# A change to a kernel

A Trainium2 kernel in Tile for eight cores. Each change is traced through the code before it is run; then its result is given, and at the end why.

## The inputs

From the reference program:

~~~python
D_MODEL = 1024
BATCH = 1
SEQ = 512
DEPTH = 1
CONV_GROUPS = 8
ATTN_HEADS = 8
HEAD_DIM = D_MODEL // (CONV_GROUPS + ATTN_HEADS)
CONV_WIDTH = CONV_GROUPS * HEAD_DIM
ATTN_WIDTH = ATTN_HEADS * HEAD_DIM
MIX_WIDTH = CONV_WIDTH + ATTN_WIDTH
IN_WIDTH = 3 * CONV_WIDTH + 3 * ATTN_WIDTH
CONV_K = 3
MOBA_BLOCK = 256
MOBA_TOPK = 3
ATTN_Q_CHUNK = 64
PEER_HEADS = 8
PEER_NKEYS = 128
PEER_N_EXPERTS = PEER_NKEYS * PEER_NKEYS
PEER_DKEY = 256
PEER_TOPK = 16
PEER_TOKEN_CHUNK = 128
NORM_EPS = 1e-6
NEG_INF = -1e30
kernel_name = "hybrid_conv_moba_peer_block"
_drawn_inputs = setup_float32
def setup_float32(seed: int = 0) -> dict:
    key = jax.random.key(0)
    ks = jax.random.split(key, 16)
    D = D_MODEL
    def nrm(k, shape, scale):
        return jax.random.normal(k, shape, jnp.float32) * scale
    return {
        "x": nrm(ks[0], (BATCH, SEQ, D), 1.0),
        "c": nrm(ks[1], (BATCH, D), 1.0),
        "ada_w": nrm(ks[2], (DEPTH, D, 6 * D), 0.5 * D ** -0.5),
        "ada_b": nrm(ks[3], (DEPTH, 6 * D), 0.02),
        "mix_pre_gain": 1.0 + nrm(ks[4], (DEPTH, D), 0.02),
        "mix_post_gain": 1.0 + nrm(ks[5], (DEPTH, D), 0.02),
        "w_in": nrm(ks[6], (DEPTH, D, IN_WIDTH), D ** -0.5),
        "conv_w": nrm(ks[7], (DEPTH, CONV_K, CONV_WIDTH), CONV_K ** -0.5),
        "group_gain": 1.0 + nrm(ks[8], (DEPTH, MIX_WIDTH), 0.02),
        "w_out": nrm(ks[9], (DEPTH, MIX_WIDTH, D), MIX_WIDTH ** -0.5),
        "ffn_pre_gain": 1.0 + nrm(ks[10], (DEPTH, D), 0.02),
        "ffn_post_gain": 1.0 + nrm(ks[11], (DEPTH, D), 0.02),
        "peer_wq": nrm(ks[12], (DEPTH, D, PEER_HEADS * PEER_DKEY), D ** -0.5),
        "peer_keys": nrm(ks[13], (DEPTH, PEER_HEADS, 2, PEER_NKEYS, PEER_DKEY // 2), (PEER_DKEY // 2) ** -0.5),
        "peer_u": nrm(ks[14], (DEPTH, PEER_N_EXPERTS, D), D ** -0.5),
        "peer_v": nrm(ks[15], (DEPTH, PEER_N_EXPERTS, D), D ** -0.5),
    }
def setup_float32(seed=0):
    import zlib
    import numpy as np
    out = dict(_drawn_inputs(seed))
    spreads = {}
    factors = {}
    for name, (base, spread) in spreads.items():
        noise = np.random.default_rng([zlib.crc32(name.encode()), seed]).standard_normal(out[name].shape)
        drawn = base * np.exp(spread * noise) if base else spread * noise
        out[name] = __import__('jax').numpy.asarray(drawn.astype(out[name].dtype))
    for name, factor in factors.items():
        out[name] = (out[name] * factor).astype(out[name].dtype)
    return out
def setup_inputs():
    return {k: jnp.asarray(v).astype(jnp.bfloat16) for k, v in setup_float32(0).items()}
~~~

## The kernel

This version passes the check below. Lines that stand in the diff are not repeated here, as marked.

~~~python
import numpy as np
import ml_dtypes
from concourse import mybir
import concourse.bass as bass
FP = mybir.dt.float32
BF = mybir.dt.bfloat16
FR = mybir.dt.float32r
U32 = mybir.dt.uint32
AF = mybir.ActivationFunctionType
ALU = mybir.AluOpType
AX = mybir.AxisListType
GRP = [list(range(8))]
EPS = 1e-6
ALL = ("core_a", "core_b", "hbm")
def input_shard_spec():
    return {
        "peer_wq": (None, None, ALL),
        "peer_keys": (None, ALL, None, None, None),
        "peer_u": (None, ALL, None),
        "peer_v": (None, ALL, None),
    }
def _consts():
    p = np.arange(128)
    ident = np.eye(128)
    mask = np.where(p[None, :] <= p[:, None], 0.0, -1e30)
    blk = (p[:, None] // 64 == p[None, :] // 64).astype(np.float64)
    selb = np.zeros((128, 8, 128))
    for b in range(8):
        for m in range(128):
            j, bb = m // 8, m % 8
            if bb == b:
                selb[np.arange(8) * 16 + j, b, m] = 1.0
    same = (p[:, None] // 8 == p[None, :] // 8).astype(np.float64)
    return np.concatenate([ident, mask, blk, same, selb.reshape(128, 1024)], axis=1).astype(ml_dtypes.bfloat16)
def kernel(tc, ins, outs):
    nc = tc.nc
    V, S, T, P, D = nc.vector, nc.scalar, nc.tensor, nc.gpsimd, nc.sync
    pid = nc.partition_id()
    PE, ACT, DVE = mybir.EngineType.PE, mybir.EngineType.Activation, mybir.EngineType.DVE
    def cc(stream, out, in_, **kw):
        with tc.collective(replica_groups=GRP, shared_outs=[out], sems=1, stream=stream) as c:
            (recv,) = c.sems
            inc = c.remote_dma_broadcast_einops(out, in_, remote_sem=recv, **kw)
            c.wait_inc(recv, inc, acquire=[out])
    def gate(dma, on):
        tc.add_manual_dep(
            dma.ins, on.ins.name,
            mybir.DependencyInfo(mybir.DependencyClass.Sync, mybir.DependencyReason.DATA), reason="load order",
        )
    psp = tc.psum_pool(name="psum", bufs=6)
    ps = psp.__enter__()
    def bank(shape, dt=FP):
        return ps.tile(shape, dt, name="bank", tag="b")
    def ubank(shape, dt=FP):
        return ps.tile(shape, dt, name="ubank", tag="u", bufs=2)
    keepc = tc.sbuf_pool(name="keep", bufs=1)
    kp = keepc.__enter__()
    cst = kp.tile([128, 3 * 128 + 1024], BF, name="cst")
    ident = kp.tile([128, 128], BF, name="ident")
    mask = cst[:, 0:128]
    selb = cst[:, 384:1408].rearrange("p (b m) -> p b m", b=8)
    identf = kp.tile([128, 128], FP, name="identf")
    blkr = kp.tile([128, 128], FR, name="blkr")
    onesr = kp.tile([128, 128], FR, name="onesr")
    samef = kp.tile([128, 128], FP, name="samef")
    io = kp.tile([128, 128, 16], BF, name="io")
    sel = kp.tile([128, 16], BF, name="sel")
    uv = [kp.tile([128, 2, 1024], BF, name=f"u{i}", tag=f"uv{i}") for i in range(8)]
    uT = kp.tile([128, 8, 2048], BF, name="uT", tag="uT")
    Wk = kp.tile([128, 8, 256], FR, name="Wk")
# ... lines 71 to 78 stand in the diff
    epsb = kp.tile([128, 1], FP, name="epsb")
    etile = kp.tile([128, 32], FP, name="etile")
    ctab = nc.inline_tensor(_consts(), name="ctab")
# ... lines 82 to 94 stand in the diff
    V.memset(onesr[:].bitcast(FP), 1.0)
    wadav = ins["ada_w"][0].rearrange("(k p) n -> p k n", p=128)
    wa = mx.tile([128, 8, 256], BF, name="wa")
    D.dma_start(out=wa[:], in_=wadav[:, :, bass.ds(pid * 256, 256)])
    x = mx.tile([128, 4, 1024], BF, name="x")
    for t in range(4):
# ... lines 101 to 135 stand in the diff
    P.dma_start(out=vb[16:24, :], in_=rows(ins["ffn_post_gain"][0]))
    gg2 = ins["group_gain"][0].rearrange("(h r p) -> h r p", h=2, r=8)
    for h in range(2):
# ... lines 139 to 146 stand in the diff
            T.transpose(up[:, k, :], uv[i // 2][:, i % 2, k * 128 : (k + 1) * 128], ident[:])
        for h, e in enumerate(engs):
# ... lines 149 to 164 stand in the diff
    def matvec(w, nb, name):
        mps = ubank([128, nb, 2])
        for i in range(nb):
            for k in range(8):
                T.matmul(mps[:, i, :], w[:, k, i * 128 : (i + 1) * 128], sc[:, k, :], start=(k == 0), stop=(k == 7))
# ... lines 170 to 205 stand in the diff
            V.tensor_scalar(hT[:, k, :], tps[k][:], a1[:, k : k + 1], sh1[:, k : k + 1], op0=ALU.mult, op1=ALU.add)
        else:
            S.activation(hT[:, k, :], tps[k][:], AF.Identity, scale=a1[:, k : k + 1], bias=sh1[:, k : k + 1])
    pt = [bank([128, 512]) for _ in range(3)]
    def proj(m, k):
        w = 128 if m < 2 else 64
        T.matmul(
            pt[m][0:w, :], wi[:, k, 2 * m : 2 * m + w // 64, :].rearrange("p a n -> p (a n)"), hT[:, k, :],
            start=(k == 0), stop=(k == 7),
        )
    for k in range(8):
        proj(0, k)
        proj(1, k)
    qs = mx.tile([128, 512], BF, name="qs")
    ks = mx.tile([128, 512], BF, name="ks")
# ... lines 221 to 374 stand in the diff
        for k in range(8):
            T.transpose(wp[:, k * 128 : (k + 1) * 128], wq[:, k, s * 128 : (s + 1) * 128], ident[:])
        S.copy(wqT[:, s, :], wp[:])
    kT = mx.tile([128, 2, 128], BF, name="kT")
    kps = ubank([128, 2, 128], BF)
    for s in range(2):
        T.transpose(kps[:, s, :], keys[:, s, :], ident[:])
    V.tensor_copy(kT[:], kps[:])
    for k2 in range(4):
        wkp = bank([128, 2, 256])
        for kk in range(2):
            k = k2 * 2 + kk
            for s in range(2):
                T.matmul(
                    wkp[:, kk, s * 128 : (s + 1) * 128], wqT[:, s, k * 128 : (k + 1) * 128], kT[:, s, :],
# ... lines 390 to 499 stand in the diff
        S.copy(rgp[:].rearrange("p a r k -> p r a k"), rg8[:].rearrange("p r (a k) -> p r a k", a=6))
# ... lines 501 to 507 stand in the diff
        bigs[q] = big
        brd = lambda f: rT[:, q, f, :][:, None, :].to_broadcast([128, 128, 16])
        V.tensor_tensor(big[:, 0], io[:], brd(0), op=ALU.is_equal)
        V.tensor_tensor(big[:, 0], big[:, 0], brd(2), op=ALU.mult)
        V.tensor_tensor(big[:, 1], io[:], brd(1), op=ALU.is_equal)
    grs = {}
    def gmat(q):
        big = bigs[q]
        for j4 in range(4):
            gps = ubank([128, 4, 128])
            for jj in range(4):
# ... lines 519 to 525 stand in the diff
        V.tensor_tensor(
            bigs[q][:, 3].rearrange("p (i r) j -> p i r j", r=8),
            ge[:].rearrange("p i (r m) -> p i r m", r=8)[:, :, :, q * 16 : (q + 1) * 16],
            grs[q][:].rearrange("p r (i j) -> p i r j", i=16), op=ALU.mult,
        )
    yrs = {}
    tail = []
    def ymat(q):
        W = bigs[q][:, 3].rearrange("p (i r) j -> p i (r j)", r=8)
        ysd = tail[0][:, 0, q, :]
        for h in range(2):
            yp = bank([128, 512])
            for i in range(16):
# ... lines 539 to 545 stand in the diff
    outv = outs[0][0].rearrange("(r q j) (b n) -> q (j b) r n", r=8, q=4, b=8)
    def store(q):
        fps = bank([128, 128])
        for b in range(8):
            T.matmul(fps[:], selb[:, b, :], yrs[q][:, b * 128 : (b + 1) * 128], start=(b == 0), stop=(b == 7))
        fq = fx.tile([128, 128], FP, name="fq", bufs=2)
        f2 = fx.tile([128, 1], FP, name="f2", bufs=2)
        S.activation(fq[:], fps[:], AF.Square, accum_out=f2[:])
        tps_ = bank([128, 1])
        T.matmul(tps_[:], samef[:], f2[:], start=True, stop=True)
        r = fx.tile([128, 1], FP, name="fr", bufs=2)
        S.activation(r[:], tps_[:], AF.Ln, scale=1.0 / 1024, bias=epsb[:])
        S.activation(r[:], r[:], AF.Exp, scale=-0.5)
        V.scalar_tensor_tensor(fq[:], fps[:], r[:], gp2n[:], op0=ALU.mult, op1=ALU.mult)
        oq = fx.tile([128, 128], BF, name="oq", bufs=2)
        V.tensor_tensor(oq[:], fq[:], x1n[:, q, :], op=ALU.add)
        og = tail[0][:, 2, q, :].rearrange("p (r n) -> p r n", r=8)
# ... lines 563 to 584 stand in the diff
    xp = bank([128, 4, 128])
# ... lines 586 to 620 stand in the diff
    ymat(3)
    store(2)
    store(3)
    ms.__exit__(None, None, None)
    ffnc.__exit__(None, None, None)
    keepc.__exit__(None, None, None)
    psp.__exit__(None, None, None)
~~~

## The check

Each version is built for the chip and then run in the instruction-level simulator with its race detector on. The run must end, and the outputs must be finite and agree with the reference within bounds. A version can fail by a data race, a semaphore race, a deadlock, NaN or inf, wrong values, a read of memory that it has not written, or a refusal by the build. The simulator fills memory that was never written with NaN and refuses most reads of bytes that still belong to an earlier tile. Tile gives a tile its slot at its first write; tiles of one tag take their slots in the order in which the code first writes them, while other ready work may be reordered; a deadlock over slots is found when the kernel is built.

## Change 1, to the kernel above

~~~diff
--- before.py
+++ after.py
@@ -71,8 +71,10 @@
     x1n = kp.tile([128, 4, 128], FP, name="x1n")
     gp2n = kp.tile([128, 128], FP, name="gp2n")
     x1 = kp.tile([128, 8, 64], FP, name="x1")
-    h2f = kp.tile([128, 2, 8, 32], FP, name="h2f")
     h2b = kp.tile([128, 8, 64], BF, name="h2b")
+    h2l = kp.tile([128, 8, 64], BF, name="h2l")
+    h2bg = kp.tile([128, 8, 8, 64], BF, name="h2bg")
+    h2lg = kp.tile([128, 8, 8, 64], BF, name="h2lg", tag="hg0")
     gp2 = kp.tile([128, 8], FP, name="gp2")
     g2x = kp.tile([128, 16, 8], FP, name="g2x")
     x1x = kp.tile([128, 4, 16, 8], FP, name="x1x")
@@ -82,13 +84,16 @@
     mixc = tc.sbuf_pool(name="mix", bufs=1)
     mx = mixc.__enter__()
     S.preload_act_table_set("natural_log_exp_and_others")
-    va = mx.tile([64, 128], BF, name="va")
+    ms = tc.manual_schedule(engines={PE, ACT, DVE, mybir.EngineType.SP})
+    ms.__enter__()
+    vc = mx.tile([8, 128], BF, name="vc")
+    va = mx.tile([56, 128], BF, name="va")
     vb = mx.tile([64, 128], BF, name="vb")
     rows = lambda ap: ap.rearrange("(a b) -> a b", b=128)
-    S.dma_start(out=ident[:], in_=ctab[:, 0:128])
-    S.dma_start(out=va[0:8, :], in_=rows(ins["c"][0]))
-    S.dma_start(out=va[8:16, :], in_=rows(ins["mix_pre_gain"][0]))
-    S.dma_start(out=va[16:64, :], in_=rows(ins["ada_b"][0]))
+    D.dma_start(out=vc[:], in_=rows(ins["c"][0]))
+    D.dma_start(out=ident[:], in_=ctab[:, 0:128])
+    S.dma_start(out=va[0:8, :], in_=rows(ins["mix_pre_gain"][0]))
+    S.dma_start(out=va[8:56, :], in_=rows(ins["ada_b"][0]))
     V.memset(vb[:], 0.0)
     V.memset(epsb[:], EPS)
     V.memset(etile[:], float(np.e))
@@ -101,35 +106,32 @@
         D.dma_start(out=x[:, t, :], in_=ins["x"][0, t * 128 : (t + 1) * 128, :])
     wi = mx.tile([128, 8, 6, 64], BF, name="wi")
     winv = ins["w_in"][0].rearrange("(k p) (s r n) -> p k s r n", p=128, s=6, r=8)
-    wid = []
-    for slot, s in enumerate((1, 3, 2, 4, 5, 0)):
-        slot = (0, 1, 2, 3, 5, 4)[slot]
-        wid.append(
-            D.dma_start(
-                out=wi[:, :, slot, :], in_=winv[:, :, s, bass.ds(pid, 1), :].rearrange("p k o n -> p k (o n)")
-            )
-        )
+    for slot, s in ((0, 1), (1, 3), (2, 2), (3, 4), (5, 5), (4, 0)):
+        D.dma_start(out=wi[:, :, slot, :], in_=winv[:, :, s, bass.ds(pid, 1), :].rearrange("p k o n -> p k (o n)"))
+    bulk = []
+    def load(out, in_, on=None):
+        d = D.dma_start(out=out, in_=in_)
+        if len(bulk) > 1:
+            gate(d, bulk[-2])
+        if on is not None:
+            gate(d, on)
+        bulk.append(d)
     wb = mx.tile([128, 8, 512], BF, name="wb")
     for h in range(2):
-        D.dma_start(out=wb[:, :, h * 256 : (h + 1) * 256], in_=wadav[:, :, bass.ds(pid * 512 + (2048 + h * 256), 256)])
-    xo = mx.tile([64, 1024], BF, name="xo")
-    D.dma_start(out=xo[:], in_=ins["x"][0, bass.ds(pid * 64, 64), :])
-    wq = mx.tile([128, 8, 256], BF, name="wq")
-    D.dma_start(out=wq[:], in_=ins["peer_wq"][0].rearrange("(k p) n -> p k n", p=128))
-    keys = mx.tile([128, 2, 128], BF, name="keys")
-    D.dma_start(out=keys[:], in_=ins["peer_keys"][0, 0].rearrange("s n k -> n s k"))
+        load(wb[:, :, h * 256 : (h + 1) * 256], wadav[:, :, bass.ds(pid * 512 + (2048 + h * 256), 256)])
     uview = ins["peer_u"][0].rearrange("(i p) d -> p i d", p=128)
     vview = ins["peer_v"][0].rearrange("(i p) d -> p i d", p=128)
+    xo = mx.tile([64, 1024], BF, name="xo")
+    load(xo[:], ins["x"][0, bass.ds(pid * 64, 64), :])
     wo = mx.tile([128, 8, 1024], BF, name="wo")
     wov = ins["w_out"][0].rearrange("(h r p) d -> h p r d", h=2, r=8)
-    ud = [None] * 8
-    for i in range(2):
-        ud[i] = D.dma_start(out=uv[i][:], in_=uview[:, 2 * i : 2 * i + 2, :])
-    for h in range(2):
-        for g in range(2):
-            D.dma_start(out=wo[h * 64 : (h + 1) * 64, g * 4 : g * 4 + 4, :], in_=wov[h, :, g * 4 : g * 4 + 4, :])
-    for i in range(2, 8):
-        ud[i] = D.dma_start(out=uv[i][:], in_=uview[:, 2 * i : 2 * i + 2, :])
+    load(uv[0][:], uview[:, 0:2, :])
+    for g in range(2):
+        for h in range(2):
+            load(wo[h * 64 : (h + 1) * 64, g * 4 : g * 4 + 4, :], wov[h, :, g * 4 : g * 4 + 4, :])
+    load(uv[1][:], uview[:, 2:4, :])
+    wq = mx.tile([128, 8, 256], BF, name="wq")
+    keys = mx.tile([128, 2, 128], BF, name="keys")
     P.dma_start(out=cst[:], in_=ctab[:, 128:1536])
     P.dma_start(out=vb[0:8, :], in_=rows(ins["mix_post_gain"][0]))
     P.dma_start(out=vb[8:16, :], in_=rows(ins["ffn_pre_gain"][0]))
@@ -139,8 +141,6 @@
         P.dma_start(out=vb[24:32, h * 64 : (h + 1) * 64], in_=gg2[h])
     P.dma_start(out=vb[32:56, 0:64], in_=ins["conv_w"][0].rearrange("k (r p) -> (k r) p", r=8))
     P.iota(io[:], pattern=[[1, 128], [0, 16]], base=0, channel_multiplier=0, allow_small_or_imprecise_dtypes=True)
-    ms = tc.manual_schedule(engines={PE, ACT, DVE})
-    ms.__enter__()
     def ut(i, engs):
         up = ubank([128, 8, 128], BF)
         for k in range(8):
@@ -149,16 +149,13 @@
             n = 8 // len(engs)
             f = V.tensor_copy if e == "v" else S.copy
             f(uT[:, h * n : (h + 1) * n, i * 128 : (i + 1) * 128], up[:, h * n : (h + 1) * n, :])
-    V.tensor_copy(identf[:], ident[:])
-    vps = ubank([128, 64], BF)
-    T.transpose(vps[:], va[:], ident[0:64, 0:64])
-    vT = mx.tile([128, 64], FP, name="vT")
-    V.tensor_copy(vT[:], vps[:])
+    cps0 = ubank([128, 8], BF)
+    T.transpose(cps0[:], vc[:], ident[0:8, 0:8])
     sg = mx.tile([128, 8], FP, name="sg")
-    S.activation(sg[:], vT[:, 0:8], AF.Exp, scale=-1.0)
+    S.activation(sg[:], cps0[:], AF.Exp, scale=-1.0)
     V.tensor_scalar_add(sg[:], sg[:], 1.0)
     V.reciprocal(sg[:], sg[:])
-    V.tensor_mul(sg[:], sg[:], vT[:, 0:8])
+    V.tensor_mul(sg[:], cps0[:], sg[:])
     sc = mx.tile([128, 8, 2], BF, name="sc")
     V.tensor_copy(sc[:, :, 0], sg[:])
     V.tensor_sub(sc[:, :, 1], sg[:], sc[:, :, 0])
@@ -170,36 +167,61 @@
         mown = mx.tile([128, nb], FP, name=name)
         return mown, V.tensor_reduce(mown[:], mps[:], axis=AX.X, op=ALU.add)
     m1o, m1i = matvec(wa, 2, "m1o")
-    for d in wid[:1]:
-        gate(d, m1i)
     mod1 = mx.tile([128, 16], FP, name="mod1")
     mod2 = mx.tile([128, 32], FP, name="mod2")
     cc("m", mod1[:].rearrange("p (r i) -> p r i", r=8), m1o[:], repeat="R p i -> S p R i")
-    ss = mx.tile([128, 4], FP, name="ss")
+    vps = ubank([128, 56], BF)
+    T.transpose(vps[:], va[:], ident[0:56, 0:56])
+    vT = mx.tile([128, 56], FP, name="vT")
+    V.tensor_copy(vT[:], vps[:])
+    ss = mx.tile([128, 5], FP, name="ss")
     rs = mx.tile([128, 4], FP, name="rs")
-    xn = [mx.tile([128, 1024], FP, name=f"xn{t}") for t in range(4)]
     junk = mx.tile([128, 2, 1024], BF, name="junk", tag="jw")
-    for t in range(4):
-        if t % 2 == 0:
-            S.activation(junk[:, 0], x[:, t, :], AF.Square, accum_out=ss[:, t : t + 1])
-        else:
-            V.scalar_tensor_tensor(
-                junk[:, 1], x[:, t, :], 1.0, x[:, t, :], op0=ALU.mult, op1=ALU.mult, accum_out=ss[:, t : t + 1]
-            )
+    xd = mx.tile([128, 4, 2, 128], BF, name="xd")
+    def square_a(t, c, o):
+        S.activation(junk[:, 0, c], x[:, t, c], AF.Square, accum_out=ss[:, o : o + 1])
+    def square_v(t, c, o):
+        V.scalar_tensor_tensor(
+            junk[:, 1, c], x[:, t, c], 1.0, x[:, t, c], op0=ALU.mult, op1=ALU.mult, accum_out=ss[:, o : o + 1]
+        )
+    tps = [bank([128, 512]) for _ in range(6)] + [ubank([128, 512]) for _ in range(2)]
+    def xscale(t):
         S.activation(rs[:, t : t + 1], ss[:, t : t + 1], AF.Ln, scale=1.0 / 1024, bias=epsb[:])
         S.activation(rs[:, t : t + 1], rs[:, t : t + 1], AF.Exp, scale=-0.5)
-        V.tensor_scalar_mul(xn[t][:], x[:, t, :], rs[:, t : t + 1])
-    V.tensor_add(mod1[:], mod1[:], vT[:, 16:32])
+    def xdiag(t):
+        r_ = rs[:, t : t + 1]
+        V.tensor_scalar_mul(xd[:, t, 0], ident[:], r_)
+        V.scalar_tensor_tensor(xd[:, t, 1], ident[:], r_, xd[:, t, 0], op0=ALU.mult, op1=ALU.subtract)
+    def xtr(t, k):
+        for h in range(2):
+            T.matmul(
+                tps[k][:, t * 128 : (t + 1) * 128], x[:, t, k * 128 : (k + 1) * 128], xd[:, t, h],
+                start=(h == 0), stop=(h == 1),
+            )
+    full, lo_, hi_ = slice(0, 1024), slice(0, 512), slice(512, 1024)
+    square_a(0, full, 0)
+    square_v(1, full, 1)
+    xscale(0)
+    xdiag(0)
+    xscale(1)
+    square_a(2, full, 2)
+    xdiag(1)
+    square_v(3, hi_, 4)
+    xscale(2)
+    square_a(3, lo_, 3)
+    xdiag(2)
+    V.tensor_add(ss[:, 3:4], ss[:, 3:4], ss[:, 4:5])
+    xscale(3)
+    xdiag(3)
+    V.tensor_add(mod1[:], mod1[:], vT[:, 8:24])
     sh1 = mod1[:, 0:8]
     a1 = mx.tile([128, 8], FP, name="a1")
-    V.scalar_tensor_tensor(a1[:], mod1[:, 8:16], 1.0, vT[:, 8:16], op0=ALU.add, op1=ALU.mult)
-    tps = [bank([128, 512]) for _ in range(6)] + [ubank([128, 512]) for _ in range(2)]
-    for t in range(4):
-        for k in range(6):
-            T.transpose(tps[k][:, t * 128 : (t + 1) * 128], xn[t][:, k * 128 : (k + 1) * 128], identf[:])
-    for k in range(6, 8):
-        for t in range(4):
-            T.transpose(tps[k][:, t * 128 : (t + 1) * 128], xn[t][:, k * 128 : (k + 1) * 128], identf[:])
+    V.scalar_tensor_tensor(a1[:], mod1[:, 8:16], 1.0, vT[:, 0:8], op0=ALU.add, op1=ALU.mult)
+    for t in range(3):
+        for k in range(8):
+            xtr(t, k)
+    for k in range(8):
+        xtr(3, k)
     hT = mx.tile([128, 8, 512], BF, name="hT")
     for k in range(8):
         if k % 2 == 0:
@@ -221,154 +243,209 @@
     vs = mx.tile([128, 4, 64], BF, name="vs")
     gcs = mx.tile([64, 512], FP, name="gcs")
     gbs = mx.tile([64, 512], FP, name="gbs")
-    S.copy(qs[64:128, :], pt[0][64:128, :])
+    S.activation(qs[64:128, :], pt[0][64:128, :], AF.Copy, scale=0.125)
     V.tensor_copy(ks[64:128, :], pt[1][64:128, :])
+    S.copy(gcs[:], pt[0][0:64, :])
     vp = bank([128, 4, 64])
     for t in range(4):
         for k in range(8):
             T.matmul(vp[:, t, :], hT[:, k, t * 128 : (t + 1) * 128], wi[:, k, 5, :], start=(k == 0), stop=(k == 7))
-    V.tensor_copy(blkr[:], cst[:, 128:256])
-    V.tensor_copy(samef[:], cst[:, 256:384])
+    P.tensor_copy(blkr[:], cst[:, 128:256])
+    P.tensor_copy(samef[:], cst[:, 256:384])
+    V.tensor_copy(identf[:], ident[:])
     V.tensor_copy(sel[:], ident[:, bass.ds(pid * 16, 16)])
     vps2 = ubank([128, 64], BF)
     T.transpose(vps2[:], vb[:], ident[0:64, 0:64])
     vT2 = mx.tile([128, 64], FP, name="vT2")
-    V.tensor_copy(vT2[:], vps2[:])
     ggo = mx.tile([128, 1], FP, name="ggo")
-    V.tensor_copy(ggo[:], vT2[:, bass.ds(pid + 24, 1)])
     dcw = mx.tile([64, 3, 64], FR, name="dcw")
     cwo = mx.tile([64, 3], FP, name="cwo")
-    for k in range(3):
-        V.tensor_copy(cwo[:, k : k + 1], vT2[0:64, bass.ds(pid + 32 + k * 8, 1)])
-    for k in range(3):
-        V.tensor_scalar_mul(dcw[:, k, :], ident[0:64, 0:64], cwo[:, k : k + 1])
-    sps_ = []
-    for i in range(4):
+    sps_ = {}
+    for i in (3, 2, 1, 0):
         n = (i + 1) * 128
         sp = bank([128, 512])
-        T.matmul(sp[:, 0:n], qs[64:128, i * 128 : n], ks[64:128, 0:n], start=True, stop=True)
-        sps_.append(sp)
+        T.matmul(sp[:, 0:n], qs[64:128, i * 128 : n], ks[64:128, 0:n], start=True, stop=False)
+        T.matmul(sp[:, i * 128 : n], ident[:], mask, start=False, stop=True)
+        sps_[i] = sp
     for k in range(8):
         proj(2, k)
-    S.copy(gcs[:], pt[0][0:64, :])
     u = mx.tile([64, 514], FR, name="uconv")
     V.memset(u[:, 0:2].bitcast(FP), 0.0)
-    nbs, zs, pes, dgs, pts, ptp = [], [], [], [], [], []
+    nbs, zs, pes, dgs, pts = {}, {}, {}, {}, {}
     def smax(i):
         n = (i + 1) * 128
-        sp = sps_[i]
-        V.tensor_add(sp[:, i * 128 : n], sp[:, i * 128 : n], mask)
         nb = mx.tile([128, 1], FP, name=f"nb{i}")
-        V.tensor_reduce(nb[:], sp[:, 0:n], axis=AX.X, op=ALU.max)
-        V.tensor_scalar_mul(nb[:], nb[:], -0.125)
+        V.tensor_reduce(nb[:], sps_[i][:, 0:n], axis=AX.X, op=ALU.max, negate=True)
+        nbs[i] = nb
+    def sexp(i):
+        n = (i + 1) * 128
         pe = mx.tile([128, 512], BF, name=f"pe{i}")
         z = mx.tile([128, 1], FP, name=f"z{i}")
-        S.activation(pe[:, 0:n], sp[:, 0:n], AF.Exp, scale=0.125, bias=nb[:], accum_out=z[:])
-        zs.append(z)
-        pes.append(pe)
+        S.activation(pe[:, 0:n], sps_[i][:, 0:n], AF.Exp, bias=nbs[i][:], accum_out=z[:])
+        zs[i] = z
+        pes[i] = pe
     def sdiag(i):
+        dg = mx.tile([128, 128], BF, name=f"dg{i}")
         V.reciprocal(zs[i][:], zs[i][:])
-        dg = mx.tile([128, 128], BF, name=f"dg{i}")
         V.tensor_scalar_mul(dg[:], ident[:], zs[i][:])
-        dgs.append(dg)
-    def spt(i, eng):
-        n = (i + 1) * 128
+        dgs[i] = dg
+    ptp = {}
+    def spt(i):
         pp = bank([128, 512])
         for b in range(i + 1):
             T.matmul(pp[:, b * 128 : (b + 1) * 128], pes[i][:, b * 128 : (b + 1) * 128], dgs[i][:], start=True, stop=True)
+        ptp[i] = pp
+    def sptc(i, eng):
+        n = (i + 1) * 128
         pt_ = mx.tile([128, 512], BF, name=f"pts{i}")
-        (S.copy if eng == "s" else V.tensor_copy)(pt_[:, 0:n], pp[:, 0:n])
-        pts.append(pt_)
-    y = mx.tile([128, 512], FP, name="y")
+        (S.copy if eng == "s" else V.tensor_copy)(pt_[:, 0:n], ptp[i][:, 0:n])
+        pts[i] = pt_
     yps = ubank([128, 512])
-    def spv(i, eng):
+    def spv(i):
         n = (i + 1) * 128
         for b in range(i + 1):
             T.matmul(
                 yps[64:128, i * 128 : n], vs[:, b, :], pts[i][:, b * 128 : (b + 1) * 128], start=(b == 0), stop=(b == i)
             )
-        (S.copy if eng == "s" else V.tensor_copy)(y[64:128, i * 128 : n], yps[64:128, i * 128 : n])
+    sq = mx.tile([128, 512], FR, name="sq")
+    rg = mx.tile([128, 512], FP, name="rgn")
+    yn = mx.tile([128, 512], BF, name="yn")
+    gps_ = {}
+    def gnorm_a(h):
+        c = slice(h * 256, (h + 1) * 256)
+        S.activation(sq[:, c], yps[:, c], AF.Square)
+    def gnorm_m(h):
+        c = slice(h * 256, (h + 1) * 256)
+        gp = bank([128, 256])
+        T.matmul(gp[:], blkr[:], sq[:, c], start=True, stop=True)
+        gps_[h] = gp
+    def gnorm_r(h):
+        c = slice(h * 256, (h + 1) * 256)
+        S.activation(rg[:, c], gps_[h][:], AF.Ln, scale=1.0 / 64, bias=epsb[:])
+        S.activation(rg[:, c], rg[:, c], AF.Exp, scale=-0.5)
+    def gnorm_y(h):
+        c = slice(h * 256, (h + 1) * 256)
+        return V.scalar_tensor_tensor(yn[:, c], yps[:, c], ggo[:], rg[:, c], op0=ALU.mult, op1=ALU.mult)
+    smax(3)
+    S.copy(vs[:], vp[:])
+    sexp(3)
+    V.tensor_mul(u[:, 2:514], gcs[:], pt[1][0:64, :])
+    smax(2)
+    S.copy(gbs[:], pt[2][0:64, :])
+    sexp(2)
+    sdiag(3)
+    spt(3)
+    smax(1)
+    sexp(1)
+    sptc(3, "v")
+    V.tensor_copy(vT2[:], vps2[:])
+    for k in range(3):
+        P.tensor_copy(cwo[:, k : k + 1], vT2[0:64, bass.ds(pid + 32 + k * 8, 1)])
+    for k in range(3):
+        P.tensor_scalar(dcw[:, k, :], ident[0:64, 0:64], cwo[:, k : k + 1], None, op0=ALU.mult)
+    P.tensor_copy(ggo[:], vT2[:, bass.ds(pid + 24, 1)])
+    sdiag(2)
+    spt(2)
     smax(0)
-    smax(1)
-    S.copy(vs[:], vp[:])
-    V.tensor_mul(u[:, 2:514], gcs[:], pt[1][0:64, :])
-    sdiag(0)
-    smax(2)
+    sexp(0)
+    spv(3)
+    sptc(2, "s")
     sdiag(1)
-    spt(0, "s")
-    smax(3)
+    spt(1)
+    spv(2)
+    sptc(1, "s")
     cps = ubank([128, 512])
     for k in range(3):
         T.matmul(cps[0:64, :], dcw[:, k, :], u[:, k : k + 512], start=(k == 0), stop=(k == 2))
-    S.copy(gbs[:], pt[2][0:64, :])
-    spt(1, "s")
-    sdiag(2)
-    spv(0, "v")
-    spv(1, "v")
-    spt(2, "s")
-    V.tensor_mul(y[0:64, :], cps[0:64, :], gbs[:])
-    sdiag(3)
-    spt(3, "v")
-    spv(2, "s")
-    sq = mx.tile([128, 512], FR, name="sq")
-    rg = mx.tile([128, 512], FP, name="rgn")
-    yn = mx.tile([128, 512], BF, name="yn")
-    def gnorm(h):
-        c = slice(h * 256, (h + 1) * 256)
-        S.activation(sq[:, c], y[:, c], AF.Square)
-        gp = bank([128, 256])
-        T.matmul(gp[:], blkr[:], sq[:, c], start=True, stop=True)
-        S.activation(rg[:, c], gp[:], AF.Ln, scale=1.0 / 64, bias=epsb[:])
-        S.activation(rg[:, c], rg[:, c], AF.Exp, scale=-0.5)
-        return V.scalar_tensor_tensor(yn[:, c], y[:, c], ggo[:], rg[:, c], op0=ALU.mult, op1=ALU.mult)
-    gnorm(0)
-    spv(3, "v")
-    yni = gnorm(1)
-    gate(ud[3], yni)
+    sdiag(0)
+    spt(0)
+    V.tensor_mul(yps[0:64, :], cps[0:64, :], gbs[:])
+    sptc(0, "v")
+    gnorm_a(1)
+    spv(1)
+    spv(0)
+    gnorm_m(1)
+    gnorm_a(0)
+    gnorm_r(1)
+    gnorm_m(0)
+    gnorm_y(1)
+    gnorm_r(0)
+    yni = gnorm_y(0)
     yr = mx.tile([128, 8, 64], BF, name="yr")
     cc("y", yr[:], yn[:], rearrange="R p (S f) -> S p R f")
+    for i in range(2, 8):
+        if i == 4:
+            load(wq[:], ins["peer_wq"][0].rearrange("(k p) n -> p k n", p=128))
+            load(keys[:], ins["peer_keys"][0, 0].rearrange("s n k -> n s k"))
+        load(uv[i][:], uview[:, 2 * i : 2 * i + 2, :], on=yni if i == 2 else None)
     m2o, _ = matvec(wb, 4, "m2o")
     cc("m", mod2[:].rearrange("p (r i) -> p r i", r=8), m2o[:], repeat="R p i -> S p R i")
     xop = bank([128, 8, 64], BF)
     for k in range(8):
         T.transpose(xop[:, k, :], xo[:, k * 128 : (k + 1) * 128], ident[0:64, 0:64])
-    V.tensor_copy(x1[:], xop[:])
-    ut(0, "sv")
-    ut(1, "sv")
-    V.tensor_add(mod2[:], mod2[:], vT[:, 32:64])
+    S.copy(x1[:], xop[:])
+    for i in range(3):
+        ut(i, "sv")
+    V.tensor_add(mod2[:], mod2[:], vT[:, 24:56])
     g1, sh2, sc2, g2 = (mod2[:, s * 8 : s * 8 + 8] for s in range(4))
     gp1 = mx.tile([128, 8], FP, name="gp1")
     V.tensor_mul(gp1[:], g1, vT2[:, 0:8])
     a2 = mx.tile([128, 8], FP, name="a2")
     V.scalar_tensor_tensor(a2[:], sc2, 1.0, vT2[:, 8:16], op0=ALU.add, op1=ALU.mult)
     V.tensor_mul(gp2[:], g2, vT2[:, 16:24])
-    op = bank([128, 8, 64])
-    for k in range(8):
-        for r in range(8):
-            T.matmul(op[:, k, :], wo[:, r, k * 128 : (k + 1) * 128], yr[:, r, :], start=(r == 0), stop=(r == 7))
-    def rms_cols(src, mid):
-        s2 = mx.tile([128, 8, 64], FR, name="sqc", bufs=2)
-        S.activation(s2[:], src, AF.Square)
-        mid()
-        sp = bank([128, 64])
-        for k in range(8):
-            T.matmul(sp[:], onesr[:], s2[:, k, :], start=(k == 0), stop=(k == 7))
-        r = mx.tile([128, 64], FP, name="rc", bufs=2)
-        S.activation(r[:], sp[:], AF.Ln, scale=1.0 / 1024, bias=epsb[:])
-        S.activation(r[:], r[:], AF.Exp, scale=-0.5)
-        return r[:, None, :].to_broadcast([128, 8, 64])
-    bc = lambda a: a.unsqueeze(2).to_broadcast([128, 8, 64])
+    H = [slice(0, 4), slice(4, 8)]
+    ops = [bank([128, 4, 64]) for _ in range(2)]
+    s2 = [[mx.tile([128, 4, 64], FR, name=f"sqc{n}{h}") for h in range(2)] for n in range(2)]
+    rr = [mx.tile([128, 64], FP, name=f"rc{n}") for n in range(2)]
+    bc = lambda a, h: a[:, H[h]].unsqueeze(2).to_broadcast([128, 4, 64])
+    rb = lambda r: r[:, None, :].to_broadcast([128, 4, 64])
     t1 = mx.tile([128, 8, 64], FP, name="t1")
     t2 = mx.tile([128, 8, 64], FP, name="t2")
-    r1 = rms_cols(op[:], lambda: V.tensor_tensor(t1[:], op[:], bc(gp1[:]), op=ALU.mult))
-    V.tensor_tensor(t1[:], t1[:], r1, op=ALU.mult)
-    V.tensor_tensor(x1[:], x1[:], t1[:], op=ALU.add)
-    r2 = rms_cols(x1[:], lambda: V.tensor_tensor(t2[:], x1[:], bc(a2[:]), op=ALU.mult))
-    V.tensor_tensor(t2[:], t2[:], r2, op=ALU.mult)
-    h2bi = V.tensor_tensor(h2b[:], t2[:], bc(sh2), op=ALU.add)
-    bch = lambda a: a.unsqueeze(2).to_broadcast([128, 8, 32])
-    for h in range(2):
-        h2i = V.tensor_tensor(h2f[:, h], t2[:, :, h * 32 : h * 32 + 32], bch(sh2), op=ALU.add)
+    t3 = mx.tile([128, 8, 64], FP, name="t3")
+    for h in range(2):
+        for k in range(4):
+            for r in range(8):
+                kk = h * 4 + k
+                T.matmul(ops[h][:, k, :], wo[:, r, kk * 128 : (kk + 1) * 128], yr[:, r, :], start=(r == 0), stop=(r == 7))
+        S.activation(s2[0][h][:], ops[h][:], AF.Square)
+        V.tensor_tensor(t1[:, H[h]], ops[h][:], bc(gp1, h), op=ALU.mult)
+    sp1 = bank([128, 64])
+    for k in range(8):
+        T.matmul(sp1[:], onesr[:], s2[0][k // 4][:, k % 4, :], start=(k == 0), stop=(k == 7))
+    S.activation(rr[0][:], sp1[:], AF.Ln, scale=1.0 / 1024, bias=epsb[:])
+    S.activation(rr[0][:], rr[0][:], AF.Exp, scale=-0.5)
+    up3 = [ubank([128, 8, 128], BF) for _ in range(2)]
+    for h in range(2):
+        for k in range(8):
+            T.transpose(up3[h][:, k, :], uv[1 + h][:, 1 - h, k * 128 : (k + 1) * 128], ident[:])
+    sp2 = bank([128, 64])
+    for h in range(2):
+        V.tensor_tensor(t1[:, H[h]], t1[:, H[h]], rb(rr[0]), op=ALU.mult)
+        V.tensor_tensor(x1[:, H[h]], x1[:, H[h]], t1[:, H[h]], op=ALU.add)
+        S.activation(s2[1][h][:], x1[:, H[h]], AF.Square)
+        if h == 0:
+            S.copy(uT[:, 0:4, 384:512], up3[0][:, 0:4])
+        for k in range(4):
+            T.matmul(sp2[:], onesr[:], s2[1][h][:, k, :], start=(h == 0 and k == 0), stop=(h == 1 and k == 3))
+    for h in range(2):
+        V.tensor_tensor(t2[:, H[h]], x1[:, H[h]], bc(a2, h), op=ALU.mult)
+    V.tensor_copy(uT[:, 4:8, 384:512], up3[0][:, 4:8])
+    S.activation(rr[1][:], sp2[:], AF.Ln, scale=1.0 / 1024, bias=epsb[:])
+    S.activation(rr[1][:], rr[1][:], AF.Exp, scale=-0.5)
+    S.copy(uT[:, 0:4, 512:640], up3[1][:, 0:4])
+    S.copy(uT[:, 4:8, 512:640], up3[1][:, 4:8])
+    for h in range(2):
+        V.tensor_tensor(t2[:, H[h]], t2[:, H[h]], rb(rr[1]), op=ALU.mult)
+        V.tensor_tensor(h2b[:, H[h]], t2[:, H[h]], bc(sh2, h), op=ALU.add)
+    for h in range(2):
+        V.tensor_tensor(t3[:, H[h]], t2[:, H[h]], bc(sh2, h), op=ALU.add)
+        V.tensor_tensor(h2l[:, H[h]], t3[:, H[h]], h2b[:, H[h]], op=ALU.subtract)
+    for dst, src in ((h2bg, h2b), (h2lg, h2l)):
+        for h in range(2):
+            cc(
+                "b", dst[:, :, H[h], :].rearrange("p r k m -> p r (k m)"), src[:, H[h]].rearrange("p k m -> p (k m)"),
+                repeat="R p f -> S p R f",
+            )
     wqT = mx.tile([128, 2, 1024], BF, name="wqT", tag="jw")
     for s in range(2):
         wp = ubank([128, 1024], BF)
@@ -390,110 +467,120 @@
                     start=True, stop=True,
                 )
         (V.tensor_copy if k2 % 2 else S.copy)(Wk[:, k2 * 2 : k2 * 2 + 2, :], wkp[:])
-    for i in range(2, 10):
+    for i in range(5, 8):
         ut(i, "sv")
     mixc.__exit__(None, None, None)
     ffnc = tc.sbuf_pool(name="ffn", bufs=1, reuse_waits="tile")
     fx = ffnc.__enter__()
-    h2g = [fx.tile([128, 8, 8, 32], FP, name=f"h2g{h}", tag=f"hg{h}") for h in range(2)]
-    h2bg = fx.tile([128, 8, 8, 64], BF, name="h2bg")
-    cc("b", h2bg[:].rearrange("p r k m -> p r (k m)"), h2b[:].rearrange("p k m -> p (k m)"), repeat="R p f -> S p R f")
-    for h in range(2):
-        cc("f", h2g[h][:].rearrange("p r k m -> p r (k m)"), h2f[:, h].rearrange("p k m -> p (k m)"), repeat="R p f -> S p R f")
     vw = [kp.tile([128, 2, 1024], BF, name=f"vw{i}", tag=f"uv{i}") for i in range(8)]
-    for i in range(8):
-        vd = D.dma_start(out=vw[i][:], in_=vview[:, 2 * i : 2 * i + 2, :])
-        if i == 0:
-            vgate = vd
+    def vload(i, on=None):
+        load(vw[i][:], vview[:, 2 * i : 2 * i + 2, :], on=on)
     ge = fx.tile([128, 16, 512], BF, name="ge")
-    def amat(i):
-        ap_ = bank([128, 512])
-        for k in range(8):
+    abk = {}
+    def amat_k(i, h):
+        if h == 0:
+            abk[i] = bank([128, 512])
+        for k in range(4 * h, 4 * h + 4):
             T.matmul(
-                ap_[:].rearrange("p (r m) -> p r m", r=8), uT[:, k, i * 128 : (i + 1) * 128], h2bg[:, :, k, :],
+                abk[i][:].rearrange("p (r m) -> p r m", r=8), uT[:, k, i * 128 : (i + 1) * 128], h2bg[:, :, k, :],
                 start=(k == 0), stop=(k == 7),
             )
-        S.activation(ge[:, i, :], ap_[:], AF.Gelu_apprx_tanh)
+    def gelu(i):
+        S.activation(ge[:, i, :], abk[i][:], AF.Gelu_apprx_tanh)
+    def amat(i):
+        amat_k(i, 0)
+        amat_k(i, 1)
+        gelu(i)
     h2p = fx.tile([128, 8, 512], FR, name="h2p")
-    def repack(h, engs):
-        for k in range(8):
-            o_ = h2p[:, k, h * 256 : (h + 1) * 256].rearrange("p (q r j) -> p r q j", q=2, r=8)
-            i_ = h2g[h][:, :, k, :].rearrange("p r (q j) -> p r q j", q=2)
-            r_ = S.copy if engs[k] == "s" else V.tensor_copy
-            last = r_(o_, i_)
-        return last
+    def repack(q, eng):
+        c = slice(q * 16, (q + 1) * 16)
+        return eng.tensor_tensor(
+            h2p[:, :, q * 128 : (q + 1) * 128].rearrange("p k (r j) -> p k r j", r=8),
+            h2bg[:, :, :, c].rearrange("p r k j -> p k r j"), h2lg[:, :, :, c].rearrange("p r k j -> p k r j"), op=ALU.add,
+        )
     v1 = fx.tile([128, 4, 2, 16], FP, name="v1")
     i16 = fx.tile([128, 4, 2, 16], U32, name="i16")
     cand = fx.tile([128, 4, 80], FP, name="cand")
     t16 = fx.tile([128, 4, 16], FP, name="t16")
     p16 = fx.tile([128, 4, 16], U32, name="p16")
+    spb = {}
     def scores(q):
-        sps = ubank([128, 256])
+        if q % 2 == 0:
+            spb[q // 2] = bank([128, 2, 256])
         for k in range(8):
-            T.matmul(sps[:], h2p[:, k, q * 128 : (q + 1) * 128], Wk[:, k, :], start=(k == 0), stop=(k == 7))
-        return sps
-    def topk(q, sps):
-        for s in range(2):
-            src = sps[:, s * 128 : (s + 1) * 128]
-            tmp = fx.tile([128, 128], FP, name="tmp", bufs=2)
+            T.matmul(
+                spb[q // 2][:, q % 2], h2p[:, k, q * 128 : (q + 1) * 128], Wk[:, k, :], start=(k == 0), stop=(k == 7)
+            )
+    def topk(h):
+        tmp = fx.tile([128, 4, 128], FP, name="tmp")
+        tmc = fx.tile([128, 2, 80], FP, name="tmc")
+        sides = [(2 * h + j, s, spb[h][:, j, s * 128 : (s + 1) * 128]) for j in range(2) for s in range(2)]
+        for q, s, src in sides:
             V.max(v1[:, q, s, 0:8], src)
+        for n, (q, s, src) in enumerate(sides):
+            V.match_replace(tmp[:, n], v1[:, q, s, 0:8], src, -3e38)
+        for n, (q, s, src) in enumerate(sides):
+            V.max(v1[:, q, s, 8:16], tmp[:, n])
+        for n, (q, s, src) in enumerate(sides):
             V.max_index(i16[:, q, s, 0:8], v1[:, q, s, 0:8], src)
-            V.match_replace(tmp[:], v1[:, q, s, 0:8], src, -3e38)
-            V.max(v1[:, q, s, 8:16], tmp[:])
-            V.max_index(i16[:, q, s, 8:16], v1[:, q, s, 8:16], tmp[:])
-        a = v1[:, q, 0, :]
-        b = v1[:, q, 1, :]
-        V.tensor_tensor(
-            cand[:, q, 0:64].rearrange("p (i j) -> p i j", i=8),
-            a[:, 0:8].unsqueeze(2).to_broadcast([128, 8, 8]), b[:, None, 0:8].to_broadcast([128, 8, 8]), op=ALU.add,
-        )
-        V.tensor_scalar_add(cand[:, q, 64:72], b[:, 8:16], a[:, 0:1])
-        V.tensor_scalar_add(cand[:, q, 72:80], a[:, 8:16], b[:, 0:1])
-        tmc = fx.tile([128, 80], FP, name="tmc", bufs=2)
-        V.max(t16[:, q, 0:8], cand[:, q, :])
-        V.max_index(p16[:, q, 0:8], t16[:, q, 0:8], cand[:, q, :])
-        V.match_replace(tmc[:], t16[:, q, 0:8], cand[:, q, :], -3e38)
-        V.max(t16[:, q, 8:16], tmc[:])
-        V.max_index(p16[:, q, 8:16], t16[:, q, 8:16], tmc[:])
+            V.max_index(i16[:, q, s, 8:16], v1[:, q, s, 8:16], tmp[:, n])
+        qq = (2 * h, 2 * h + 1)
+        for q in qq:
+            a, b = v1[:, q, 0, :], v1[:, q, 1, :]
+            V.tensor_tensor(
+                cand[:, q, 0:64].rearrange("p (i j) -> p i j", i=8),
+                a[:, 0:8].unsqueeze(2).to_broadcast([128, 8, 8]), b[:, None, 0:8].to_broadcast([128, 8, 8]), op=ALU.add,
+            )
+            V.tensor_scalar_add(cand[:, q, 64:72], b[:, 8:16], a[:, 0:1])
+            V.tensor_scalar_add(cand[:, q, 72:80], a[:, 8:16], b[:, 0:1])
+        for q in qq:
+            V.max(t16[:, q, 0:8], cand[:, q, :])
+        for q in qq:
+            V.match_replace(tmc[:, q % 2], t16[:, q, 0:8], cand[:, q, :], -3e38)
+        for q in qq:
+            V.max(t16[:, q, 8:16], tmc[:, q % 2])
+        for q in qq:
+            V.max_index(p16[:, q, 0:8], t16[:, q, 0:8], cand[:, q, :])
+            V.max_index(p16[:, q, 8:16], t16[:, q, 8:16], tmc[:, q % 2])
     rT = fx.tile([128, 4, 3, 16], BF, name="rT")
     def lookup(h):
         qq = slice(2 * h, 2 * h + 2)
         sm = lambda name, dt=FP: fx.tile([128, 2, 16], dt, name=name, bufs=2)
-        te, rt = sm("te"), fx.tile([128, 2, 3, 16], BF, name="rt", bufs=2)
+        te, rt = sm("te"), fx.tile([128, 3, 2, 16], BF, name="rt", bufs=2)
         zz = fx.tile([128, 2], FP, name="zz", bufs=2)
         V.tensor_tensor(te[:], t16[:, qq], t16[:, qq, 0:1].to_broadcast([128, 2, 16]), op=ALU.subtract)
         P.tensor_tensor(te[:], etile[:].rearrange("p (a b) -> p a b", a=2), te[:], op=ALU.pow)
-        hi, lo, hf, lf, m7, m8, m9, ta = sm("hi", U32), sm("lo", U32), sm("hf"), sm("lf"), sm("m7"), sm("m8"), sm("m9"), sm("ta")
+        hi, lo, hf, lf, m9, m8 = sm("hi", U32), sm("lo", U32), sm("hf"), sm("lf"), sm("m9"), sm("m8")
         V.tensor_single_scalar(hi[:], p16[:, qq], 3, op=ALU.logical_shift_right)
         V.tensor_single_scalar(lo[:], p16[:, qq], 7, op=ALU.bitwise_and)
         V.tensor_copy(hf[:], hi[:])
         V.tensor_copy(lf[:], lo[:])
-        V.tensor_single_scalar(m7[:], hf[:], 8.0, op=ALU.is_lt)
-        V.tensor_single_scalar(m8[:], hf[:], 8.0, op=ALU.is_equal)
+        ij = fx.tile([128, 2, 2, 16], BF, name="ij", bufs=2)
+        ib = fx.tile([128, 2, 2, 16], BF, name="ib", bufs=2)
         V.tensor_single_scalar(m9[:], hf[:], 9.0, op=ALU.is_equal)
-        ij = fx.tile([128, 2, 2, 16], BF, name="ij", bufs=2)
+        V.tensor_scalar(m8[:], hf[:], 8.0, 8.0, op0=ALU.is_equal, op1=ALU.mult)
+        V.scalar_tensor_tensor(ij[:, 1], hf[:], 9.0, lf[:], op0=ALU.is_lt, op1=ALU.mult)
         V.scalar_tensor_tensor(m9[:], lf[:], 8.0, m9[:], op0=ALU.add, op1=ALU.mult)
-        V.scalar_tensor_tensor(m8[:], lf[:], 8.0, m8[:], op0=ALU.add, op1=ALU.mult)
-        V.tensor_tensor(hf[:], hf[:], m7[:], op=ALU.mult)
-        V.tensor_tensor(lf[:], lf[:], m7[:], op=ALU.mult)
+        V.scalar_tensor_tensor(hf[:], hf[:], 8.0, hf[:], op0=ALU.is_lt, op1=ALU.mult)
+        V.tensor_tensor(ij[:, 1], ij[:, 1], m8[:], op=ALU.add)
+        V.tensor_copy(ib[:].rearrange("p s q k -> p q s k"), i16[:, qq])
         V.tensor_tensor(ij[:, 0], hf[:], m9[:], op=ALU.add)
-        V.tensor_tensor(ij[:, 1], lf[:], m8[:], op=ALU.add)
-        ib = fx.tile([128, 2, 2, 16], BF, name="ib", bufs=2)
-        V.tensor_copy(ib[:], i16[:, qq])
-        for s in range(2):
-            eq = fx.tile([128, 2, 16, 16], BF, name="eq", bufs=2)
-            V.tensor_tensor(
-                eq[:], io[:, None, 0:16, :].to_broadcast([128, 2, 16, 16]),
-                ij[:, s].unsqueeze(2).to_broadcast([128, 2, 16, 16]), op=ALU.is_equal,
+        eq = fx.tile([128, 4, 16, 16], BF, name="eq")
+        f4 = lambda t_: t_[:].rearrange("p s q k -> p (s q) k")
+        V.tensor_tensor(
+            eq[:], io[:, None, 0:16, :].to_broadcast([128, 4, 16, 16]),
+            f4(ij).unsqueeze(2).to_broadcast([128, 4, 16, 16]), op=ALU.is_equal,
+        )
+        V.tensor_tensor(eq[:], eq[:], f4(ib).unsqueeze(3).to_broadcast([128, 4, 16, 16]), op=ALU.mult)
+        with nc.allow_low_precision(reason="small integers, one nonzero term"):
+            V.tensor_reduce(
+                rt[:, 0:2].rearrange("p f q k -> p (f q) k"), eq[:].rearrange("p a m k -> p a k m"), axis=AX.X, op=ALU.add
             )
-            V.tensor_tensor(eq[:], eq[:], ib[:, :, s, :].unsqueeze(3).to_broadcast([128, 2, 16, 16]), op=ALU.mult)
-            with nc.allow_low_precision(reason="small integers, one nonzero term"):
-                V.tensor_reduce(rt[:, :, s, :], eq[:].rearrange("p q m k -> p q k m"), axis=AX.X, op=ALU.add)
         V.tensor_reduce(zz[:], te[:], axis=AX.X, op=ALU.add)
         V.reciprocal(zz[:], zz[:])
-        V.tensor_tensor(rt[:, :, 2, :], te[:], zz[:].unsqueeze(2).to_broadcast([128, 2, 16]), op=ALU.mult)
+        V.tensor_tensor(rt[:, 2], te[:], zz[:].unsqueeze(2).to_broadcast([128, 2, 16]), op=ALU.mult)
         rg8 = fx.tile([128, 8, 96], BF, name=f"rg8{h}")
-        cc("r", rg8[:], rt[:].rearrange("p q f k -> p (q f k)"), repeat="R p f -> S p R f")
+        cc("r", rg8[:], rt[:].rearrange("p f q k -> p (f q k)"), repeat="R p f -> S p R f")
         return rg8
     def unpack(h, rg8):
         rgp = fx.tile([128, 6, 8, 16], BF, name="rgp", bufs=2)
@@ -501,7 +588,7 @@
         rps = ubank([128, 6, 16])
         for a in range(6):
             T.matmul(rps[:, a, :], rgp[:, a].rearrange("p r k -> p (r k)"), sel[:], start=True, stop=True)
-        S.copy(rT[:, 2 * h : 2 * h + 2], rps[:].rearrange("p (q f) j -> p q f j", q=2))
+        S.copy(rT[:, 2 * h : 2 * h + 2].rearrange("p q f j -> p f q j"), rps[:].rearrange("p (f q) j -> p f q j", q=2))
     bigs = {}
     def onehot(q):
         big = fx.tile([128, 4, 128, 16], BF, name="bigq", bufs=2)
@@ -519,7 +606,7 @@
                 j = j4 * 4 + jj
                 T.matmul(gps[:, jj, :], big[:, 1, :, j], big[:, 0, :, j], start=True, stop=True)
             S.copy(big[:, 2, :, j4 * 4 : j4 * 4 + 4].rearrange("p i j -> p j i"), gps[:])
-        gr = fx.tile([128, 8, 256], BF, name="gr", tag=f"hg{q % 2}")
+        gr = fx.tile([128, 8, 256], BF, name="gr", bufs=2)
         cc("g", gr[:], big[:, 2].rearrange("p (s i) j -> p s (i j)", s=8), rearrange="R p S f -> S p R f")
         grs[q] = gr
     def wmul(q):
@@ -539,7 +626,11 @@
                 T.matmul(
                     yp[:], W[:, i], vw[i // 2][:, i % 2, h * 512 : (h + 1) * 512], start=(i == 0), stop=(i == 15)
                 )
-            (S.copy if h else V.tensor_copy)(ysd[:, h * 512 : (h + 1) * 512], yp[:])
+            if q == 3 and h == 1:
+                S.copy(ysd[:, 512:768], yp[:, 0:256])
+                V.tensor_copy(ysd[:, 768:1024], yp[:, 256:512])
+            else:
+                S.copy(ysd[:, h * 512 : (h + 1) * 512], yp[:])
         yrv = tail[0][:, 1, q, :]
         cc("s", yrv, ysd, rearrange="R (S j) f -> S (R j) f")
         yrs[q] = yrv
@@ -563,22 +654,46 @@
         cc("o", og, oq[:], repeat="R p n -> S p R n")
         D.dma_start(out=outv[q], in_=og)
     S.preload_act_table_set("gelu_apprx_tanh_and_others")
-    for i in range(3):
+    for h in range(2):
+        for i in range(3):
+            amat_k(i, h)
+            if h:
+                gelu(i)
+    P.tensor_copy(g2x[:], gp2[:, None, :].to_broadcast([128, 16, 8]))
+    P.tensor_copy(x1x[:].rearrange("p q j b -> p (q j) b"), x1[:].rearrange("p b m -> p m b"))
+    repack(0, V)
+    vg = repack(1, V)
+    repack(2, P)
+    repack(3, P)
+    for i in range(8):
+        vload(i, on=vg if i == 0 else None)
+    scores(0)
+    amat(3)
+    scores(1)
+    topk(0)
+    amat(4)
+    rg0 = lookup(0)
+    scores(2)
+    amat(5)
+    scores(3)
+    topk(1)
+    amat(6)
+    for i in range(7, 11):
+        ut(i + 1, "ss")
         amat(i)
-    lr = repack(0, "vsvsvsvs")
-    s0 = scores(0)
-    s1 = scores(1)
-    topk(0, s0)
-    lr = repack(1, "ssssssss")
-    gate(vgate, lr)
-    amat(3)
-    amat(4)
-    topk(1, s1)
-    s2 = scores(2)
-    s3 = scores(3)
-    rg0 = lookup(0)
-    V.tensor_copy(g2x[:], gp2[:, None, :].to_broadcast([128, 16, 8]))
-    V.tensor_copy(x1x[:].rearrange("p q j b -> p (q j) b"), x1[:].rearrange("p b m -> p m b"))
+    unpack(0, rg0)
+    onehot(0)
+    onehot(1)
+    for i in range(11, 13):
+        ut(i + 1, "ss")
+        amat(i)
+    gmat(0)
+    rg1 = lookup(1)
+    ut(14, "ss")
+    amat(13)
+    gmat(1)
+    ut(15, "ss")
+    amat(14)
     fp_ = bank([128, 128])
     T.transpose(fp_[:], g2x[:].rearrange("p j b -> p (j b)"), identf[:])
     S.copy(gp2n[:], fp_[:])
@@ -586,35 +701,20 @@
     for q in range(4):
         T.transpose(xp[:, q, :], x1x[:, q].rearrange("p j b -> p (j b)"), identf[:])
     S.copy(x1n[:], xp[:])
-    for i in range(10, 16):
-        ut(i, "ss")
-        amat(i - 5)
-    topk(2, s2)
-    topk(3, s3)
-    unpack(0, rg0)
-    onehot(0)
-    amat(11)
-    amat(12)
-    gmat(0)
-    onehot(1)
-    rg1 = lookup(1)
-    amat(13)
-    gmat(1)
-    amat(14)
     amat(15)
-    unpack(1, rg1)
     S.preload_act_table_set("natural_log_exp_and_others")
     tail.append(kp.tile([128, 4, 4, 1024], BF, name="tail", tag="uT"))
     wmul(0)
     ymat(0)
+    unpack(1, rg1)
     onehot(2)
+    wmul(1)
     gmat(2)
-    wmul(1)
     ymat(1)
     onehot(3)
-    gmat(3)
     store(0)
     wmul(2)
+    gmat(3)
     ymat(2)
     store(1)
     wmul(3)
~~~

### Trace

1. The hunks in order.
   - Keep pool: `h2f` goes. `h2l`, `h2bg` and `h2lg` (tag `hg0`) come in.
   - Manual schedule: it opens earlier and gains SP. `va` splits into `vc` and a 56-row `va`.
   - Loads: `load` chains bulk DMAs with `gate(d, bulk[-2])`. `wq`, `keys` and `uv[2..7]` move behind `yni`.
   - Head: `cps0` feeds `sg`, and `vT` columns shift by 8.
   - RMS: `xn` and its transposes give way to `xd` matmuls. `ss` gets a fifth column.
   - Attention: order 3,2,1,0, mask through PE, `negate=True`, y kept in `yps`, some small copies on Pool.
   - Output projection: halves `ops` and `s2`; new `up3`, `sp1`, `sp2`; four `cc("b")`.
   - FFN: `amat_k`, a new `repack`, paired `scores`/`topk`, `lookup` in (f q) order, `unpack` altered, `gr` with two slots.
   - Tail: `ymat` copies and the issue order change.

2. Vectors. `va[0:8]` holds the pre gain and `va[8:56]` holds 48 rows of `ada_b`. `mod1` adds `vT[:, 8:24]` (16), `a1` takes `vT[:, 0:8]`, and `mod2` adds `vT[:, 24:56]` (32). All three match the row order. `V.tensor_mul(sg[:], cps0[:], sg[:])` has one PSUM input, within the limit the Trainium skill's PSUM page gives for VectorE.

3. RMS. `xd[:,t,0]` is bf16(r) on the diagonal and `xd[:,t,1]` is the remainder. x^T times each, summed, gives x·r. For t=0, k=0 the group is start at h=0, stop at h=1, then closed. The next t restarts the same bank on other columns and clears only bits, so t=0's sums stay. For t=3, `ss[:,3]` holds columns 0–511 and `ss[:,4]` columns 512–1023; the add precedes `xscale(3)` by data dependence. It closes.

4. Mask. `sp[:, 0:n]` is written with start, then ident^T·mask with `start=False` on columns i*128..n, whose bits are set. For i=3 that is columns 384–511, for i=0 columns 0–127. q is scaled by 0.125, an exact power of two, and the bias is the negated maximum. The values agree with the old form.

5. Can the six `b` slots deadlock? Live at `sp0`: pt1, vp, sp3, sp2, sp1, with pt0 freed by `S.copy(gcs[:], pt[0][0:64, :])`. That makes six. `pt[2]` then needs one more. `S.copy(vs[:], vp[:])` frees vp and needs only PE work already issued; the multiply into `u` frees pt1 after `smax(3)`. Neither waits on `proj(2)`. No cycle.

6. `u` slots and `yps`. First writes run vps2, yps, cps; `cps` takes vps2's slot after `V.tensor_copy(vT2[:], vps2[:])`. Attention starts clear quadrants 2 and 3 only. The multiply by `gbs` writes partitions 0–63. `gnorm_a(1)` reads columns 256–511 after `spv(3)`, `spv(2)` and that multiply. `gnorm_a(0)` follows `spv(0)`. Tile orders same-bank pairs across engines. It closes.

7. Pool operands. `blkr`, `samef`, `cwo`, `dcw`, `ggo`, `g2x`, `x1x` and `h2p` are all SBUF, as are their sources (`cst`, `vT2`, `ident`, `gp2`, `x1`, `h2bg`, `h2lg`). No PSUM operand reaches Pool.

8. SP queue. `vload(7)` waits for `uv[7]`'s last readers, `ut(14)` and `ut(15)`, and these come on PE behind `unpack(0, rg0)`. The SP instructions printed after it are only the output stores, so no printed edge closes a cycle. Which queue issues the remote DMA in `cc` is not printed and is not guessed.

9. Space in the mix phase.
   - Keep pool: 108,740 bytes. Largest parts are `uv` 32768, `uT` 32768, `Wk` 8192, `h2bg` 8192, `h2lg` 8192 and `io` 4096.
   - Mix pool: 26624 for `wa`, `x`, `wi`, `wb`; 2048 + 4096 + 512 + 16384 for `xo`, `wq`, `keys`, `wo`; 768 for the vector rows; 6144 for `junk`, `xd`; 8192 for `hT`; 6656 for `qs`, `ks`, `vs`, `gcs`, `gbs`; 9216 for `pe`, `dg`, `pts`; 8968 for `dcw`, `u`, `sq`, `rg`, `yn`, `yr`; 10752 for `sqc`, `t1..t3`, `kT`. That is 100,360, plus about 1,450 of small tiles.
   - Sum: about 210,550 against about 208 KiB, or about 212,800. Rounding small tiles to 32 bytes adds about 400. It fits.
   - The FFN pool comes to roughly 93 KB, smaller than mix.

10. Expert coverage. `up3[0]` reads `uv[1][:, 1]` (block 3) into columns 384:512; `up3[1]` reads `uv[2][:, 0]` (block 4) into 512:640. `ut` covers 0–2, 5–7, 8–11, 12–13, 14 and 15, and each `amat(i)` follows its block. Every `uT` column is written before it is read.

11. `repack`. Column q*128 + r*16 + j takes token q*16 + j of core r, the old order. hi + lo restores h2 to about 16 bits. In `scores`, q=1 starts in q=0's bank after q=0's group has closed. `topk` writes `tmp[:, n]` before each of its readers.

12. `lookup`. hf<8 gives (hf, lf), hf=8 gives (0, lf+8), hf=9 gives (lf+8, 0), all as before. `ij`, `ib` and `eq` use a=(s q), and the reduction writes `rt[:, 0:2]` as (f q). `rt[:, 2]` holds the weights. The wire order is therefore a = 2f + q.

13. `unpack`. The matmuls write `rps[:, a, :]` with a = 2f + q. Does the copy land each block in `rT[q, f]`? The output view is `rT[...].rearrange("p q f j -> p f q j")`, shape [128, 3, 2, 16]. The input view is `rps[:].rearrange("p (f q) j -> p q f j", q=2)`, shape [128, 2, 3, 16]. The output walks f outside q; the input walks q outside f. Both have 96 elements. Block by block:
    - n=0: (f0,q0) lands in (f0,q0), right.
    - n=1: input (q0,f1) lands in (f0,q1).
    - n=2: input (q0,f2) lands in (f1,q0).
    - n=3: input (q1,f0) lands in (f1,q1).
    - n=4: input (q1,f1) lands in (f2,q0).
    - n=5: right.

    Four of six blocks are misplaced, for both h=0 and h=1.

14. Effect. `onehot(0)` compares `io` with `brd(1)`, which now holds softmax weights below 1 instead of second indices. Almost none equals an integer, so `big[:, 1]` is nearly all zero and the expert mix of q=0 vanishes. For q=1, `brd(0)` holds q=0's second indices and `brd(2)` holds an index as weight. q=2 and q=3 repeat this. All values stay finite: `store` adds `epsb` before Ln. The FFN branch is normalised and then scaled by `gp2n`, so losing or scrambling it moves the output by its full size.

15. The rest. `gr` with two slots is released by `wmul(q)` before q+2 needs it: `wmul(0)` precedes `gmat(2)` and `wmul(1)` precedes `gmat(3)`. The split copy in `ymat(3)` covers columns 512–1023.

16. Weighing. The one fault found is the (f, q) against (q, f) walk in `unpack`, certain on every schedule. The two views also differ in shape, so a builder that compares shapes would refuse the copy; the Trainium skill does not say that ScalarE demands equal shapes, and the element counts agree. On the printed lines the kernel is forecast to run to the end with wrong FFN contributions.

Verdict before the run: it gives wrong values (chance of passing: 4 in 100).

### Result

The version passed the check.

## Why change 1 passed

A near version was refused by the build:

~~~text
AssertionError: tensor_scalar on nc.gpsimd: op0=divide and op1=bypass must each be one of bypass, add, subtract, mult, max, min, is_equal, is_gt, is_ge, is_le, is_lt, the Pool engine's TENSOR_SCALAR op set (neuron-cc: NCC_IXCG966 "Instruction engine check failed (Pool)"; a bit-vector op pair is a Vector-engine-only form there, NCC_IBIR766). not_equal and the bit-vector ops run on nc.vector.tensor_scalar; divide, pow, mod and abs_max on neither engine's tensor_scalar
~~~

From that version to this one:

~~~diff
--- before.py
+++ after.py
@@ -287,5 +287,6 @@
     def sdiag(i):
         dg = mx.tile([128, 128], BF, name=f"dg{i}")
-        P.tensor_scalar(dg[:], ident[:], zs[i][:], None, op0=ALU.divide)
+        V.reciprocal(zs[i][:], zs[i][:])
+        V.tensor_scalar_mul(dg[:], ident[:], zs[i][:])
         dgs[i] = dg
     ptp = {}
~~~

No run isolates one reason for the pass. The place that the near version pins is `sdiag`. This version computes 1/z with `V.reciprocal(zs[i][:], zs[i][:])` and scales the identity with `V.tensor_scalar_mul(dg[:], ident[:], zs[i][:])`, both on VectorE. The near version put `P.tensor_scalar(..., op0=ALU.divide)` there. The build refused it because `divide` is not in the Pool engine's TENSOR_SCALAR op set, and the message adds that neither engine's `tensor_scalar` has it. That rule comes from the message. The change's one new Pool `tensor_scalar`, in `dcw`, uses `op0=ALU.mult`, which the message lists.

The values hold too. `lookup` sends `rt` in (f q k) order, so block a is 2f + q. `unpack` reads it with `rps[:].rearrange("p (f q) j -> p f q j", q=2)` and writes through `rT[...].rearrange("p q f j -> p f q j")`. Both views are [128, 3, 2, 16] and walk q inside f, so all six blocks land in place. What a mismatched pair would do is not run.

On a chip. No chip run of this version is shown, and a pass in the simulator leaves that open.

The trace in hindsight. Step 13 went wrong by misquoting. It gave the input view as `"p (f q) j -> p q f j"`, while the printed line is `rps[:].rearrange("p (f q) j -> p f q j", q=2)`. The four misplaced blocks, and the shape mismatch that step 16 mentions, come from that misquotation. Rereading the added line beside the removed one would have shown it: only the removed one ends in `p q f j`. Step 14's vanished expert mix falls with it, and so does step 16's forecast of wrong FFN contributions. Step 14 also contradicts step 13's own list: block n=5 is right there, so `brd(2)` of q=1 would still hold the weights, and the index used as a weight (n=4) would sit in `brd(2)` of q=0. The passing version has no such fault, and step 12's wire order stands.

No step visited `sdiag`. Step 7 checked Pool operands for PSUM only, never whether the Pool op itself, such as `op0=ALU.mult` in `dcw`, is allowed. The keep-pool total of 108,740 and the listed mix total of 100,360 recount correctly.

To carry over. When a packed layout changes order, copy the producer's and the consumer's rearrange strings exactly and compare both views' axis order before calling blocks misplaced. When `tensor_scalar` work moves to Pool, check its op against the Pool op set as well as its memory; `divide` is refused.
